# A change to a kernel

A Trainium2 kernel in Tile. Each change is traced through the code before it is run; then its result is given, and at the end why.

## The inputs

From the reference program:

~~~python
D_MODEL = 1024
BATCH = 1
SEQ = 512
DEPTH = 1
POOL_WIDTH = D_MODEL // 2
POOL_GROUPS = 4
POOL_GROUP_WIDTH = POOL_WIDTH // POOL_GROUPS
POOL_WINDOWS = (2, 4, 8, 16)
CONV_WIDTH = D_MODEL // 2
CONV_KERNEL = 31
N_BRANCHES = 2
IN_WIDTH = POOL_WIDTH + 2 * CONV_WIDTH + N_BRANCHES * D_MODEL
PEER_HEADS = 8
PEER_KEY_DIM = 256
PEER_HALF_DIM = PEER_KEY_DIM // 2
N_KEYS = 128
N_EXPERTS = N_KEYS * N_KEYS
PEER_TOPK_HALF = 16
PEER_TOPK = 16
PEER_CHUNK = 128
N_MOD = 6
EPS = 1e-6
kernel_name = "hybrid_pool_conformer_peer_adaln"
_drawn_inputs = setup_inputs
def setup_inputs(seed: int = 0) -> dict:
    key = jax.random.key(seed)
    ks = jax.random.split(key, 24)
    def nrm(k, shape, scale):
        return jax.random.normal(k, shape, jnp.float32) * scale
    def gain(k, shape):
        return 1.0 + 0.05 * jax.random.normal(k, shape, jnp.float32)
    L = DEPTH
    return {
        "x": nrm(ks[0], (BATCH, SEQ, D_MODEL), 1.0),
        "c": nrm(ks[1], (BATCH, D_MODEL), 1.0),
        "ada_w": nrm(ks[2], (L, D_MODEL, N_MOD * D_MODEL), 0.5 * D_MODEL ** -0.5),
        "ada_b": nrm(ks[3], (L, N_MOD * D_MODEL), 0.01),
        "norm1_g": gain(ks[4], (L, D_MODEL)),
        "w_in": nrm(ks[5], (L, D_MODEL, IN_WIDTH), D_MODEL ** -0.5),
        "b_in": nrm(ks[6], (L, IN_WIDTH), 0.01),
        "pool_w": nrm(ks[7], (L, POOL_GROUPS, POOL_GROUP_WIDTH, POOL_GROUP_WIDTH), POOL_GROUP_WIDTH ** -0.5),
        "pool_scale": gain(ks[8], (L, POOL_WIDTH)),
        "pool_up": nrm(ks[9], (L, POOL_WIDTH, D_MODEL), POOL_WIDTH ** -0.5),
        "dw_kernel": nrm(ks[10], (L, CONV_KERNEL, CONV_WIDTH), CONV_KERNEL ** -0.5),
        "dw_bias": nrm(ks[11], (L, CONV_WIDTH), 0.01),
        "conv_ln_g": gain(ks[12], (L, CONV_WIDTH)),
        "conv_ln_b": nrm(ks[13], (L, CONV_WIDTH), 0.01),
        "conv_out": nrm(ks[14], (L, CONV_WIDTH, D_MODEL), CONV_WIDTH ** -0.5),
        "w_out": nrm(ks[15], (L, D_MODEL, D_MODEL), D_MODEL ** -0.5),
        "norm2_g": gain(ks[16], (L, D_MODEL)),
        "w_query": nrm(ks[17], (L, D_MODEL, PEER_HEADS * PEER_KEY_DIM), D_MODEL ** -0.5),
        "sub_keys_1": nrm(ks[18], (L, N_KEYS, PEER_HALF_DIM), PEER_HALF_DIM ** -0.5),
        "sub_keys_2": nrm(ks[19], (L, N_KEYS, PEER_HALF_DIM), PEER_HALF_DIM ** -0.5),
        "expert_u": nrm(ks[20], (L, N_EXPERTS, D_MODEL), D_MODEL ** -0.5),
        "expert_v": nrm(ks[21], (L, N_EXPERTS, D_MODEL), PEER_HEADS ** -0.5),
        "final_g": gain(ks[22], (D_MODEL,)),
    }
def setup_inputs(seed=0):
    import zlib
    import numpy as np
    out = dict(_drawn_inputs(seed))
    spreads = {}
    factors = {'ada_b': 5.793,
     'norm1_g': 4.995,
     'b_in': 32.221,
     'pool_scale': 6.507,
     'dw_bias': 53.14,
     'conv_ln_g': 48.409,
     'conv_ln_b': 64.0,
     'norm2_g': 22.096}
    for name, (base, spread) in spreads.items():
        noise = np.random.default_rng([zlib.crc32(name.encode()), seed]).standard_normal(out[name].shape)
        drawn = base * np.exp(spread * noise) if base else spread * noise
        out[name] = __import__('jax').numpy.asarray(drawn.astype(out[name].dtype))
    for name, factor in factors.items():
        out[name] = (out[name] * factor).astype(out[name].dtype)
    return out
~~~

## The kernel

This version passes the check below.

~~~python
from contextlib import ExitStack
import concourse.bass as bass
import concourse.tile as tile
from concourse import mybir
from concourse.masks import make_identity
F32 = mybir.dt.float32
F16 = mybir.dt.float16
I32 = mybir.dt.int32
U32 = mybir.dt.uint32
AF = mybir.ActivationFunctionType
OP = mybir.AluOpType
AX = mybir.AxisListType
PSUM = bass.MemoryType.PSUM
P = 128
T = 512
D = 1024
NDC = D // P
NH = 8
TOPK = 16
HK = NH * TOPK
NB = 128
NA = T - NB
NTILE = 128
KCONV = 31
EPS = 1e-6
WS = 256.0
IWS = 1.0 / WS
VS = 64.0
GS = 4096.0
TG = 8
TST = 16
NS = 49
LAG, SPEND, DB, HOLD, VX = 3, 1.1, 3, 4, 1
LASTN = 3
XL = 124
GF = 0
GB = 3
TV = 4
SW = 0.9
SWE = 15
WSP = 0.25
ADAB = 3
FU = 3
BUD = 3.9
PL = ()
LNO = (1, 2, 2, 3, 4, 5, 6)
NPC = 6
EO = 0
POOLU = ((1, 1), (1, 2), (1, 3), (1, 5), (1, 7))
XA = 1
UL = 6
PEU = ()
BU, BV = 2.9, 0.7
STAIR = [TOPK // (a + 1) for a in range(TOPK)]
NCAND = sum(STAIR)
STARTS = [sum(STAIR[:a]) for a in range(TOPK)]
COLS = {}
_n = 0
for _name, _w in (("c", 8), ("ada_b", 48), ("norm1_g", 8), ("norm2_g", 8), ("b_in", 28),
                  ("pool_scale", 4), ("dw_bias", 4), ("conv_ln_g", 4), ("conv_ln_b", 4),
                  ("dw_kernel", 4 * KCONV)):
    COLS[_name] = (_n, _w)
    _n += _w
NCOLS = _n
def body(tc, xt, cols, c_row, ada_n, ada_t, win, pool_w, pup, cvo, wout, wq, keys, ut, un, vn, fg, out, dbg=None):
    nc = tc.nc
    V, A, G, PE, SP = nc.vector, nc.scalar, nc.gpsimd, nc.tensor, nc.sync
    es = ExitStack()
    const = es.enter_context(tc.tile_pool(name="const", bufs=1))
    stream = es.enter_context(tc.tile_pool(name="stream", bufs=1))
    dram = es.enter_context(tc.tile_pool(name="dram", bufs=1, space=bass.MemoryType.DRAM))
    ps_s = es.enter_context(tc.tile_pool(name="ps_s", bufs=2, space=PSUM))
    es.enter_context(tc.manual_schedule())
    def dump(name, ap):
        if dbg is not None and name in dbg:
            SP.dma_start(dbg[name], ap)
    def bc_row(ap, n):
        return bass.AP(tensor=ap.tensor, offset=ap.offset, ap=[[0, P], [1, n]])
    colt = const.tile([P, NCOLS], F32, name="colt")
    SP.dma_start(colt, cols)
    def col(name):
        o, w = COLS[name]
        return colt[:, o:o + w]
    ident = const.tile([P, P], F32, name="ident")
    make_identity(nc, ident)
    identh = const.tile([P, P], F16, name="identh")
    V.tensor_copy(identh, ident)
    ones_d = const.tile([P, P], F32, name="ones_d")
    V.memset(ones_d, 1.0 / D)
    ones_c = const.tile([P, P], F32, name="ones_c")
    V.memset(ones_c, 1.0 / 512)
    eps = const.tile([P, 1], F32, name="eps")
    V.memset(eps, EPS)
    warm = const.tile([P, 1], F32, name="warm")
    keyt = const.tile([P, 2, P], F32, name="keyt")
    h2hi = const.tile([P, NDC, T], F16, name="h2hi")
    h2lo = const.tile([P, NDC, T], F16, name="h2lo")
    h2b = const.tile([P, D], F32, name="h2b")
    gate2 = const.tile([P, D], F32, name="gate2")
    x1d = dram.tile([T // P, P, D], F32, name="x1d")
    wd = dram.tile([NA // TST, P, P, TST], F32, name="wd")
    def load_unit(src, bufs=4, pool=None):
        f = (pool or stream).tile([P, 1024], F32, name="unit_f", tag="f32", bufs=bufs)
        SP.dma_start(f, src)
        return f
    def high(f, scale, bufs=4, pool=None):
        hi = (pool or stream).tile([P, 1024], F16, name="unit_hi", tag="hi", bufs=bufs)
        A.activation(hi, f, AF.Copy, scale=scale)
        return hi
    def low(f, hi, scale, bufs=4, pool=None, eng=None):
        lo = (pool or stream).tile([P, 1024], F16, name="unit_lo", tag="lo", bufs=bufs)
        if eng is None:
            V.scalar_tensor_tensor(lo, f, scale, hi, op0=OP.mult, op1=OP.subtract)
        else:
            A.activation(f, f, AF.Copy, scale=scale)
            eng.tensor_tensor(lo, f, hi, op=OP.subtract)
        return hi, lo
    order = [8, 4, 9, 5, 0, 10, 6, 1, 11, 7, 2, 20, 21, 22, 3] + [23 + j for j in range(5)] + [12 + j for j in range(8)]
    units = [win[j] for j in order] + [pup[j] for j in range(4)] + [cvo[j] for j in range(4)]
    units += [wout[j] for j in range(8)] + [wq[j] for j in range(16)] + [ut[j] for j in range(NTILE)]
    loaded, highs, halves, used = {}, {}, {}, [0]
    def run_ahead(n, nl=4, nh=3, ns=2):
        for j in range(n, min(n + nl, len(units))):
            if j not in loaded:
                loaded[j] = load_unit(units[j])
        for j in range(n, min(n + nh, len(units))):
            if j not in highs:
                highs[j] = high(loaded[j], WS)
        for j in range(n, min(n + ns, len(units))):
            if j not in halves:
                halves[j] = low(loaded[j], highs[j], WS, eng=G if j in PL else None)
    def next_unit():
        n = used[0]
        used[0] += 1
        run_ahead(n)
        return halves.pop(n)
    def lows_ahead():
        run_ahead(used[0], nl=0, nh=0, ns=2)
    fill = []
    def spend(us, width=1):
        k = 0
        while us > 0 and fill:
            g = fill[k % min(width, len(fill))]
            try:
                us -= next(g)
                k += 1
            except StopIteration:
                fill.remove(g)
        return us
    def mm3(o, a, b, start, stop):
        PE.matmul(o, a[0], b[0], start=start, stop=False)
        PE.matmul(o, a[0], b[1], start=False, stop=False)
        PE.matmul(o, a[1], b[0], start=False, stop=stop)
    xs_ = ExitStack()
    xp = xs_.enter_context(tc.tile_pool(name="xp", bufs=1, side="right"))
    x_t = xp.tile([P, NDC, T], F32, name="x_t")
    fs = ExitStack()
    front = fs.enter_context(tc.tile_pool(name="front", bufs=1))
    pfs = ExitStack()
    psf = pfs.enter_context(tc.tile_pool(name="psf", bufs=1, space=PSUM))
    def ps():
        return psf.tile([P, 512], F32, name="mm", tag="mm", bufs=4)
    def dense(rhs, p=None):
        hi, lo = next_unit()
        p = ps()
        for k in range(NDC):
            s = slice(k * P, (k + 1) * P)
            mm3(p, (hi[:, s], lo[:, s]), (rhs[0][:, k], rhs[1][:, k]), k == 0, k == NDC - 1)
        return p
    crow = front.tile([P, D], F32, name="crow")
    SP.dma_start(crow, bc_row(c_row, D))
    A.activation(crow, crow, AF.Silu)
    cact = front.tile([P, NDC], F32, name="cact")
    A.activation(cact, col("c"), AF.Silu)
    mods = [const.tile([P, NDC], F32, name=f"mod{b}") for b in range(6)]
    sig = front.tile([P, 16, T], F32, name="sig")
    def load_ada(u):
        f = front.tile([P, D], F32, name="ada_f", tag="ada_f", bufs=ADAB)
        SP.dma_start(f, ada_t[u - 2 * NDC])
        return f
    def modulate(k, acol, scol, r, hi, lo):
        if k < NDC:
            V.scalar_tensor_tensor(sig[:, k], x_t[:, k], acol[:, k:k + 1], r, op0=OP.mult, op1=OP.mult)
            A.activation(hi[:, k], sig[:, k], AF.Identity, bias=scol[:, k:k + 1])
        if k:
            V.scalar_tensor_tensor(lo[:, k - 1], sig[:, k - 1], scol[:, k - 1:k], hi[:, k - 1],
                                   op0=OP.add, op1=OP.subtract)
    def first_units(n, psum, rhs, per_chunk, finish):
        outs = [psum() for _ in range(n)]
        n0 = used[0]
        used[0] += n
        for k in range(NDC + n):
            per_chunk(k)
            for j in range(n):
                c = k - 1 - j
                if 0 <= c < NDC:
                    hi, lo = halves[n0 + j]
                    s = slice(c * P, (c + 1) * P)
                    mm3(outs[j], (hi[:, s], lo[:, s]), (rhs[0][:, c], rhs[1][:, c]), c == 0, c == NDC - 1)
                    if c == NDC - 1:
                        halves[n0 + j] = None
                        finish(j, outs[j])
    yc = front.tile([P, 4, T], F32, name="yc")
    hhi = front.tile([P, NDC, T], F16, name="hhi")
    hlo = front.tile([P, NDC, T], F16, name="hlo")
    shift1, a1 = mods[0], mods[1]
    early = {}
    def start_load(j):
        if j < NDC:
            for b in range(2):
                n = (2 * j + b) % 6
                f = sig[:, 8 + 2 * n:10 + 2 * n] if n < 4 else yc[:, 2 * n - 8:2 * n - 6]
                f = early[b, j] = f.rearrange("p a b -> p (a b)")
                SP.dma_start(f, ada_n[b * NDC + j])
    pn1 = psf.tile([P, 512], F32, name="ssq", tag="st", bufs=2)
    for j in range(XA):
        start_load(j)
    for k in range(NDC):
        SP.dma_start(x_t[:, k], xt[:, k])
        sq = front.tile([P, 512], F32, name="sq", tag="rstd" if k == 0 else "sql", bufs=1 if k == 0 else 4)
        A.activation(sq, x_t[:, k], AF.Square)
        if k == 0:
            sq0 = sq
        elif k < NDC - 1:
            V.tensor_tensor(sq0, sq0, sq, op=OP.add)
    PE.matmul(pn1, ones_d, sq0, start=True, stop=False)
    PE.matmul(pn1, ones_d, sq, start=False, stop=True)
    for j in range(XA, 3):
        start_load(j)
    rstd = front.tile([P, 512], F32, name="rstd")
    A.activation(rstd, pn1, AF.Sqrt, bias=eps)
    b1 = front.tile([P, NDC], F32, name="b1")
    V.scalar_tensor_tensor(b1, col("ada_b")[:, 8:16], 1.0, col("norm1_g"), op0=OP.add, op1=OP.mult)
    pmod = psf.tile([P, 512], F32, name="pmod", tag="st", bufs=2)
    def start_mod(k):
        for b in range(2):
            f = early.pop((b, k))
            if (b, k) in PEU:
                for c in range(NDC):
                    PE.matmul(pmod[:, 2 * k + b:2 * k + b + 1], f[:, c * P:(c + 1) * P], cact[:, c:c + 1],
                              start=(c == 0), stop=(c == NDC - 1))
                mcol[b, k] = pmod[:, 2 * k + b:2 * k + b + 1]
            elif (b, k) in POOLU:
                m = mcol[b, k] = mods[b][:, k:k + 1]
                G.tensor_tensor(f, f, crow, op=OP.mult)
                A.activation(f, f, AF.Copy, accum_out=m)
            else:
                m = mcol[b, k] = mods[b][:, k:k + 1]
                V.scalar_tensor_tensor(f, f, 1.0, crow, op0=OP.mult, op1=OP.mult, accum_out=m)
        start_load(k + 3)
    mcol = {}
    bin_ = col("b_in")
    dwk = front.tile([P, 4 * KCONV], F32, name="dwk")
    V.tensor_scalar(dwk, col("dw_kernel"), IWS, None, op0=OP.mult)
    bws = front.tile([P, 4], F32, name="bws")
    V.tensor_scalar(bws, bin_[:, 4:8], WS, None, op0=OP.mult)
    PADC = KCONV - 1
    pw = front.tile([P, 4, P], F32, name="pw")
    rec = front.tile([P, 4, 16], F32, name="rec")
    for q in range(4):
        for i in range(16):
            G.memset(rec[:, q, i:i + 1], 1.0 / min(i + 1, 2 << q))
    mxhi = front.tile([P, 4, T], F16, name="mxhi")
    mxlo = front.tile([P, 4, T], F16, name="mxlo")
    ychi = front.tile([P, 4, T], F16, name="ychi")
    yclo = front.tile([P, 4, T], F16, name="yclo")
    def conv(q, g):
        y = ps_s.tile([P, 512], F32, name="s_ps", tag="s_ps", bufs=2)
        V.tensor_scalar(y, g[:, 0:T], dwk[:, q * KCONV:q * KCONV + 1], col("dw_bias")[:, q:q + 1],
                        op0=OP.mult, op1=OP.add)
        yield 0.6
        for i in range(1, KCONV):
            V.scalar_tensor_tensor(y, g[:, i:i + T], dwk[:, q * KCONV + i:q * KCONV + i + 1], y,
                                   op0=OP.mult, op1=OP.add)
            yield 0.68
        A.activation(yc[:, q], y, AF.Copy)
    def windows(q, p):
        pt = front.tile([P, 16 + T], F32, name="pt", bufs=2)
        G.memset(pt[:, :16], 0.0)
        A.activation(pt[:, 16:], p, AF.Identity, scale=IWS, bias=bin_[:, q:q + 1])
        cur, step = pt, 1
        while step < (2 << q):
            nx = front.tile([P, 16 + T], F32, name="win%d" % step, tag="pwa" if step in (1, 4) else "pwb", bufs=1)
            if 4 * step <= (2 << q):
                G.memset(nx[:, :16], 0.0)
            G.tensor_tensor(nx[:, 16:], cur[:, 16:], cur[:, 16 - step:16 - step + T], op=OP.add)
            cur, step = nx, 2 * step
        return cur, pt
    def pooled(q, cur, pt):
        df = front.tile([P, T], F32, name="df", tag="df", bufs=2)
        V.scalar_tensor_tensor(df, cur[:, 16:], 0.5 / (1 << q), pt[:, 16:], op0=OP.mult, op1=OP.subtract)
        V.tensor_tensor(df[:, :16], cur[:, 16:32], rec[:, q], op=OP.mult)
        V.tensor_tensor(df[:, :16], df[:, :16], pt[:, 16:32], op=OP.subtract)
        return df
    def pool_map(q, df):
        pm = ps()
        PE.matmul(pm, pw[:, q], df, start=True, stop=True)
        A.activation(mxhi[:, q], pm, AF.Copy, scale=col("pool_scale")[:, q:q + 1])
        V.scalar_tensor_tensor(mxlo[:, q], pm, col("pool_scale")[:, q:q + 1], mxhi[:, q],
                               op0=OP.mult, op1=OP.subtract)
    nada = [2 * NDC]
    adaf = []
    def ada_load():
        if nada[0] < 6 * NDC:
            adaf.append((nada[0], load_ada(nada[0])))
            nada[0] += 1
    def ada_step():
        if adaf:
            u, f = adaf.pop(0)
            b, j = divmod(u, NDC)
            G.tensor_tensor(f, f, crow, op=OP.mult)
            A.activation(f, f, AF.Copy, accum_out=mods[b][:, j:j + 1])
            if j == NDC - 1:
                G.tensor_tensor(mods[b], mods[b], col("ada_b")[:, b * 8:(b + 1) * 8], op=OP.add)
    lnorm = {}
    def ln_mean():
        lnorm["mu"] = psf.tile([P, 512], F32, name="mu", tag="st", bufs=2)
        ys = front.tile([P, 512], F32, name="ys", tag="sql", bufs=4)
        G.tensor_tensor(ys, yc[:, 0], yc[:, 1], op=OP.add)
        G.tensor_tensor(ys, ys, yc[:, 2], op=OP.add)
        lnorm["ys"] = ys
    def ln_mean2():
        PE.matmul(lnorm["mu"], ones_c, lnorm["ys"], start=True, stop=False)
        PE.matmul(lnorm["mu"], ones_c, yc[:, 3], start=False, stop=True)
    def ln_center():
        for q in range(4):
            V.tensor_tensor(yc[:, q], yc[:, q], lnorm["mu"], op=OP.subtract)
        lnorm["sq"] = []
        for q in range(4):
            sq = front.tile([P, 512], F32, name="sql", tag="sql", bufs=4)
            A.activation(sq, yc[:, q], AF.Square)
            lnorm["sq"].append(sq)
            if q in (1, 2):
                G.tensor_tensor(lnorm["sq"][0], lnorm["sq"][0], sq, op=OP.add)
    def ln_var():
        pv = psf.tile([P, 512], F32, name="var", tag="st", bufs=2)
        PE.matmul(pv, ones_c, lnorm["sq"][0], start=True, stop=False)
        PE.matmul(pv, ones_c, lnorm["sq"][3], start=False, stop=True)
        lnorm["r"] = front.tile([P, 512], F32, name="rstdc", tag="rstd")
        A.activation(lnorm["r"], pv, AF.Sqrt, bias=eps)
    def ln_scale():
        V.reciprocal(lnorm["r"], lnorm["r"])
        for q in range(4):
            V.tensor_tensor(yc[:, q], yc[:, q], lnorm["r"], op=OP.mult)
    def ln_silu():
        run_ahead(used[0], nl=3, nh=3, ns=2)
        for q in range(4):
            A.activation(yc[:, q], yc[:, q], AF.Silu, scale=col("conv_ln_g")[:, q:q + 1],
                         bias=col("conv_ln_b")[:, q:q + 1])
            A.activation(ychi[:, q], yc[:, q], AF.Copy)
    def ln_low():
        for q in range(4):
            V.tensor_tensor(yclo[:, q], yc[:, q], ychi[:, q], op=OP.subtract)
    LN = (ln_mean, ln_mean2, ln_center, ln_var, ln_scale, ln_silu, ln_low)
    at = {}
    def after(n, f, *a):
        at.setdefault(n, []).append((f, a))
    gated, wins, dfs = {}, {}, {}
    def do_df(q):
        dfs[q] = pooled(q, *wins[q])
    def do_map(q):
        pool_map(q, dfs[q])
    def start_chunk(k):
        e = max(0, k - NDC) + FU - EO
        run_ahead(0, nl=min(k + 2, FU) if k < 6 else FU + 3, nh=min(k + 1, FU) if k < NDC else e, ns=min(k, FU) if k <= NDC else e)
        if k == 0:
            start_mod(0)
            start_mod(1)
            V.reciprocal(rstd, rstd)
        if k + 2 < NDC:
            start_mod(k + 2)
        if k < NDC:
            s = slice(k, k + 1)
            V.tensor_tensor(shift1[:, s], mcol[0, k], col("ada_b")[:, s], op=OP.add)
            V.scalar_tensor_tensor(a1[:, s], mcol[1, k], col("norm1_g")[:, s], b1[:, s], op0=OP.mult, op1=OP.add)
        if k <= NDC:
            modulate(k, a1, shift1, rstd, hhi, hlo)
        if k == 6:
            ada_load()
            SP.dma_start(pw, pool_w)
            SP.dma_start(keyt, keys)
    def unit_out(n, p):
        j = order[n]
        budget = BUD
        if 8 <= j < 12:
            sg = gated[j - 8] = front.tile([P, T], F32, name="sg", bufs=2)
            A.activation(sg, p, AF.Sigmoid, scale=IWS, bias=bin_[:, j:j + 1])
        elif 4 <= j < 8:
            g = front.tile([P, PADC + T], F32, name="glu", bufs=4)
            G.memset(g[:, :PADC], 0.0)
            V.scalar_tensor_tensor(g[:, PADC:], p, bws[:, j - 4:j - 3], gated[j - 4], op0=OP.add, op1=OP.mult)
            fill.append(conv(j - 4, g))
            budget -= 0.7
        elif j < 4:
            wins[j] = windows(j, p)
            after(n + 2, do_df, j)
            after(n + 4, do_map, j)
        else:
            A.activation(sig[:, j - 12], p, AF.Sigmoid, scale=IWS, bias=bin_[:, j:j + 1])
        if n >= FU:
            lows_ahead()
        for f, a in at.get(n, []):
            f(*a)
            budget -= 0.8
        ada_step()
        ada_load()
        spend(budget, 2)
        if not fill and n > 12 and "c" not in lnorm:
            lnorm["c"] = n
            for k, f in zip(LNO, LN):
                after(n + k, f)
    first_units(FU, ps, (hhi, hlo), start_chunk, unit_out)
    dump("hhi", hhi)
    for n in range(FU, len(order)):
        unit_out(n, dense((hhi, hlo)))
    nu = len(order)
    if fill:
        spend(1e9, 2)
        for f in LN:
            f()
    dump("yc", yc)
    def half(rhs):
        hi, lo = next_unit()
        r = []
        for jj in range(2):
            p = ps()
            for k in range(4):
                s = slice(k * 256 + jj * P, k * 256 + (jj + 1) * P)
                mm3(p, (hi[:, s], lo[:, s]), (rhs[0][:, k], rhs[1][:, k]), k == 0, k == 3)
            r.append(p)
        return r
    for u in range(4):
        for jj, p in enumerate(half((mxhi, mxlo))):
            j = 2 * u + jj
            V.scalar_tensor_tensor(sig[:, j], p, IWS, sig[:, j], op0=OP.mult, op1=OP.mult)
        lows_ahead()
        for f, a in at.get(nu + u, []):
            f(*a)
        ada_step()
        ada_load()
    mghi, mglo = hhi, hlo
    mg_lows = []
    def mg_low(j, m):
        V.tensor_tensor(mglo[:, j], m, mghi[:, j], op=OP.subtract)
    for u in range(4):
        for jj, p in enumerate(half((ychi, yclo))):
            j = 2 * u + jj
            m = front.tile([P, T], F32, name="m", tag="sql", bufs=4)
            V.scalar_tensor_tensor(m, p, IWS, sig[:, 8 + j], op0=OP.mult, op1=OP.mult)
            G.tensor_tensor(m, m, sig[:, j], op=OP.add)
            A.activation(mghi[:, j], m, AF.Copy)
            mg_lows.append((j, m))
            if len(mg_lows) > 1:
                mg_low(*mg_lows.pop(0))
        lows_ahead()
        ada_step()
        ada_load()
    mg_low(*mg_lows.pop(0))
    while adaf or nada[0] < 6 * NDC:
        ada_step()
        ada_load()
    gate1, shift2, a2 = mods[2], mods[3], mods[4]
    V.tensor_scalar(gate1, gate1, IWS, None, op0=OP.mult)
    V.scalar_tensor_tensor(a2, a2, 1.0, col("norm2_g"), op0=OP.add, op1=OP.mult)
    pn2 = psf.tile([P, 512], F32, name="ssq2", tag="st", bufs=2)
    sqs = {}
    A.activation(warm, eps, AF.Sqrt)
    for j in range(NDC):
        p = dense((mghi, mglo))
        V.scalar_tensor_tensor(x_t[:, j], p, gate1[:, j:j + 1], x_t[:, j], op0=OP.mult, op1=OP.add)
        sqs[j] = front.tile([P, 512], F32, name="sq2", tag="sql", bufs=4) if j else yc[:, 0]
        A.activation(sqs[j], x_t[:, j], AF.Square)
        lows_ahead()
        if 0 < j < NDC - 1:
            G.tensor_tensor(sqs[0], sqs[0], sqs[j], op=OP.add)
    PE.matmul(pn2, ones_d, sqs[0], start=True, stop=False)
    PE.matmul(pn2, ones_d, sqs[NDC - 1], start=False, stop=True)
    dump("x1t", x_t)
    rstd2 = front.tile([P, 512], F32, name="rstd2", tag="rstd")
    A.activation(rstd2, pn2, AF.Sqrt, bias=eps)
    V.reciprocal(rstd2, rstd2)
    pfs.close()
    prs = ExitStack()
    psr = prs.enter_context(tc.tile_pool(name="psr", bufs=1, space=PSUM))
    def natural(src, dst, hf):
        p = psr.tile([P, 4, P], F32, name="nat", tag="w", bufs=3)
        for k in range(4):
            src(p[:, k], hf * 4 + k)
        A.activation(dst, p.rearrange("p a b -> p (a b)"), AF.Copy)
    def x1_piece(t, hf):
        xs = sig[:, 8 + 2 * t + hf] if t < 3 else xp.tile([P, 512], F32, name="xs", tag="xs", bufs=2)
        natural(lambda o, k: PE.transpose(o, x_t[:, k, t * P:(t + 1) * P], ident), xs, hf)
        SP.dma_start(x1d[t, :, hf * 512:(hf + 1) * 512], xs)
    pieces = [(x1_piece, (t, hf)) for t in range(4) for hf in range(2)]
    for f, a in pieces[:NPC]:
        f(*a)
    pieces = pieces[NPC:]
    n2 = used[0]
    def second_chunk(k):
        e = max(2, k - NDC + 2)
        run_ahead(n2, nl=min(k + 4, 6), nh=e + 1, ns=e)
        if k <= NDC:
            modulate(k, a2, shift2, rstd2, h2hi, h2lo)
    def q_tile():
        return psr.tile([P, 512], F32, name="q_ps", tag="q", bufs=2)
    firsts = {}
    first_units(2, q_tile, (h2hi, h2lo), second_chunk, firsts.__setitem__)
    fs.close()
    ring = es.enter_context(tc.tile_pool(name="ring", bufs=1, reuse_waits="tile"))
    bsel = es.enter_context(tc.tile_pool(name="bsel", bufs=1, reuse_waits="tile"))
    eidx = bsel.tile([P, HK], I32, name="eidx")
    bgate = bsel.tile([P, HK], F32, name="bgate")
    pre = bsel.tile([P, HK], F32, name="pre")
    rs = ExitStack()
    sel = rs.enter_context(tc.tile_pool(name="sel", bufs=1, reuse_waits="tile"))
    S = {}
    cur = {}
    def u_steps(n):
        while n > 0:
            if not cur:
                cur.update(i=len(S), k=0, w=next_unit(), p=ps_s.tile([P, 512], F32, name="s_ps", tag="s_ps", bufs=2)[:, 0:NA])
            k = cur["k"]
            hi, lo = cur["w"]
            s = slice(k * P, (k + 1) * P)
            mm3(cur["p"], (hi[:, s], lo[:, s]), (h2hi[:, k, NB:], h2lo[:, k, NB:]), k == 0, k == NDC - 1)
            cur["k"] += 1
            n -= 1
            if cur["k"] == UL:
                lows_ahead()
            if cur["k"] == NDC:
                sg = ring.tile([P, NA], F32, name="s_sb", tag="s_sb", bufs=NS)
                A.activation(sg, cur["p"], AF.Gelu_apprx_tanh, scale=IWS)
                S[cur["i"]] = sg
                cur.clear()
    i16 = sel.tile([P, TOPK, NH], F16, name="i16")
    for j in range(TOPK):
        G.memset(i16[:, j], float(j))
    i128 = sel.tile([P, P, TG], F16, name="i128")
    G.iota(i128, pattern=[[1, P], [0, TG]], base=0, channel_multiplier=0,
           allow_small_or_imprecise_dtypes=True)
    vals = [[sel.tile([P, NH, TOPK], F32, name=f"v{t}{s}") for s in range(2)] for t in range(4)]
    idxs = [[sel.tile([P, NH, TOPK], U32, name=f"i{t}{s}") for s in range(2)] for t in range(4)]
    def h2_piece(hf):
        def src(o, k):
            PE.matmul(o, h2hi[:, k, 0:P], identh, start=True, stop=False)
            PE.matmul(o, h2lo[:, k, 0:P], identh, start=False, stop=True)
        natural(src, h2b[:, hf * 512:(hf + 1) * 512], hf)
    gbs = {}
    def gate_bc(hf):
        gbs[hf] = xp.tile([P, 4, P], F32, name="gb", tag="xs", bufs=2)
        for k in range(4):
            A.activation(gbs[hf][:, k], mods[5][:, hf * 4 + k:hf * 4 + k + 1].to_broadcast([P, P]), AF.Copy)
    def gate_piece(hf):
        def src(o, k):
            PE.matmul(o, gbs[hf][:, k % 4], ident, start=True, stop=True)
        natural(src, gate2[:, hf * 512:(hf + 1) * 512], hf)
    pieces += [(f, (hf,)) for f in (h2_piece, gate_bc, gate_piece) for hf in range(2)]
    def top16(ch, sc):
        hd, hf = divmod(ch, 2)
        vi = [(vals[t][hf], idxs[t][hf], wqp.tile([P, P], F32, name="s2", bufs=4)) for t in range(4)]
        for t, (v, ix, s2) in enumerate(vi):
            V.max(v[:, hd, 0:8], sc[:, t])
        for t, (v, ix, s2) in enumerate(vi):
            V.max_index(ix[:, hd, 0:8], v[:, hd, 0:8], sc[:, t])
        for t, (v, ix, s2) in enumerate(vi):
            V.match_replace(s2, v[:, hd, 0:8], sc[:, t], -3.0e38)
        for t, (v, ix, s2) in enumerate(vi):
            V.max(v[:, hd, 8:16], s2)
        for t, (v, ix, s2) in enumerate(vi):
            V.max_index(ix[:, hd, 8:16], v[:, hd, 8:16], s2)
    top = sel.tile([P, 4, NH, TOPK], F32, name="top")
    pos = sel.tile([P, 4, NH, TOPK], U32, name="pos")
    def select(h0, t):
        v1, v2 = [v[:, h0:h0 + 4] for v in vals[t]]
        cand = sel.tile([P, 4, NCAND], F32, name="cand", bufs=2)
        def add(a0, na, nb, o0):
            o = cand[:, :, o0:o0 + na * nb].rearrange("p h (a b) -> p h a b", b=nb)
            V.tensor_tensor(o, v1[:, :, a0:a0 + na].unsqueeze(3).to_broadcast([P, 4, na, nb]),
                            v2[:, :, None, 0:nb].to_broadcast([P, 4, na, nb]), op=OP.add)
        for a in range(5):
            add(a, 1, STAIR[a], STARTS[a])
        add(5, 3, 2, STARTS[5])
        add(8, 8, 1, STARTS[8])
        yield 0.8
        hs = range(4)
        s2 = [sel.tile([P, NCAND], F32, name="c2", bufs=8) for h in hs]
        for h in hs:
            V.max(top[:, t, h0 + h, 0:8], cand[:, h])
        yield 0.5
        for h in hs:
            V.max_index(pos[:, t, h0 + h, 0:8], top[:, t, h0 + h, 0:8], cand[:, h])
        yield 0.5
        for h in hs:
            V.match_replace(s2[h], top[:, t, h0 + h, 0:8], cand[:, h], -3.0e38)
        yield 0.5
        for h in hs:
            V.max(top[:, t, h0 + h, 8:16], s2[h])
        yield 0.5
        for h in hs:
            V.max_index(pos[:, t, h0 + h, 8:16], top[:, t, h0 + h, 8:16], s2[h])
        yield 0.5
    wqs = ExitStack()
    wqp = wqs.enter_context(tc.tile_pool(name="wqp", bufs=1, reuse_waits="tile"))
    qs = {}
    for ch in range(17):
        if ch < 16:
            if ch < 2:
                p = firsts[ch]
            else:
                hi, lo = next_unit()
                p = q_tile()
                for k in range(NDC):
                    s = slice(k * P, (k + 1) * P)
                    mm3(p, (hi[:, s], lo[:, s]), (h2hi[:, k], h2lo[:, k]), k == 0, k == NDC - 1)
                lows_ahead()
                if ch == 15:
                    run_ahead(used[0], nl=4, nh=4, ns=3)
            qs[ch] = wqp.tile([P, 512], F32, name="qs", bufs=2)
            A.activation(qs[ch], p, AF.Copy, scale=IWS)
        if ch:
            p2 = psr.tile([P, 4, P], F32, name="sc_ps", tag="sc", bufs=1)
            for t in range(4):
                PE.matmul(p2[:, t], qs[ch - 1][:, t * P:(t + 1) * P], keyt[:, (ch - 1) % 2], start=True, stop=True)
            sc = wqp.tile([P, 4, P], F32, name="sc", bufs=3)
            A.activation(sc, p2, AF.Copy)
            top16(ch - 1, sc)
        if ch == 8:
            for t in range(4):
                fill.append(select(0, t))
        if ch < SWE:
            spend(SW)
        if pieces:
            f, a = pieces.pop(0)
            f(*a)
    assert not pieces
    dump("h2b", h2b)
    wqs.close()
    xs_.close()
    aT = sel.tile([P, 2, NA], F16, name="aT")
    gT = sel.tile([P, 2, NA], F16, name="gT")
    gL = sel.tile([P, NA], F32, name="gL")
    ss_ = ExitStack()
    sel2 = ss_.enter_context(tc.tile_pool(name="sel2", bufs=1, side="right", reuse_waits="tile"))
    def tree_sum(x, n):
        while n > 1:
            h = n // 2
            V.tensor_tensor(x[:, 0:h], x[:, 0:h], x[:, n - h:n], op=OP.add)
            n = n - h
            yield 0.07 + n * HK / 1024 * 0.55
    late = []
    slot = 0
    ex = sel2.tile([P, 4, NH, TOPK], F32, name="ex")
    sm = sel2.tile([P, 4, NH], F32, name="sm")
    gt = sel2.tile([P, 4, HK], F32, name="gt")
    def softmax():
        tv = top.rearrange("p t h k -> p (t h) k")
        V.tensor_tensor(ex.rearrange("p t h k -> p (t h) k"), tv, tv[:, :, 0:1].to_broadcast([P, 4 * NH, TOPK]),
                        op=OP.subtract)
        late.append((exps, (), slot))
        yield 0.6
    def exps():
        A.activation(ex, ex, AF.Exp)
        fill.insert(0, gates())
    def gates():
        sv = sm.rearrange("p t h -> p (t h)")
        V.tensor_reduce(sv, ex.rearrange("p t h k -> p (t h) k"), axis=AX.X, op=OP.add)
        V.reciprocal(sv, sv)
        yield 0.9
        for t in range(4):
            o = bgate if t == 0 else gt[:, t]
            V.tensor_tensor(o.rearrange("p (k h) -> p k h", h=NH), ex[:, t].rearrange("p h k -> p k h"),
                            sm[:, t, None, :].to_broadcast([P, TOPK, NH]), op=OP.mult)
            done.add(t)
            yield 0.2
    done = set()
    def decode(t, sel2):
        pf = sel2.tile([P, HK], F16, name="pf", bufs=2 if t else 1)
        V.tensor_copy(pf.rearrange("p (k h) -> p k h", h=NH), pos[:, t].rearrange("p h k -> p k h"))
        ge = sel2.tile([P, 15, HK], F16, name="ge", tag="ge", bufs=DB if t else 1)
        yield 0.2
        for j in range(15):
            V.tensor_scalar(ge[:, j], pf, float(STARTS[j + 1]), 64.0 + STAIR[j], op0=OP.is_ge, op1=OP.mult)
            if j % 5 == 4:
                yield 0.5
        yield from tree_sum(ge, 15)
        gi = sel2.tile([P, HK], I32, name="gi", bufs=2 if t else 1)
        ra = sel2.tile([P, 2, HK], F16, name="ra", bufs=2 if t else 1)
        V.tensor_copy(gi, ge[:, 0])
        yield 0.15
        V.tensor_single_scalar(gi, gi, 6, op=OP.arith_shift_right)
        yield 0.15
        V.tensor_copy(ra[:, 0], gi)
        yield 0.15
        V.scalar_tensor_tensor(pf, ra[:, 0], 64.0, pf, op0=OP.mult, op1=OP.add)
        yield 0.2
        V.tensor_tensor(ra[:, 1], pf, ge[:, 0], op=OP.subtract)
        yield 0.15
        it = sel2.tile([P, 2, HK], F16, name="it", bufs=3 if t else 1)
        for s in range(2):
            ixh = sel2.tile([P, TOPK, NH], F16, name="ixh", bufs=2 if t else 1)
            V.tensor_copy(ixh, idxs[t][s].rearrange("p h a -> p a h"))
            eq = sel2.tile([P, TOPK, HK], F16, name="eq", tag="ge", bufs=DB if t else 1)
            V.tensor_tensor(eq.rearrange("p a (k h) -> p a k h", h=NH),
                            ra[:, s].rearrange("p (k h) -> p k h", h=NH)[:, None].to_broadcast([P, TOPK, TOPK, NH]),
                            i16[:, :, None, :].to_broadcast([P, TOPK, TOPK, NH]), op=OP.is_equal)
            yield 1.3
            V.tensor_tensor(eq.rearrange("p a (k h) -> p a k h", h=NH),
                            eq.rearrange("p a (k h) -> p a k h", h=NH),
                            ixh[:, :, None, :].to_broadcast([P, TOPK, TOPK, NH]), op=OP.mult)
            yield 1.2
            yield from tree_sum(eq, TOPK)
            V.tensor_copy(it[:, s], eq[:, 0])
            yield 0.1
        if t == 0:
            ef = sel2.tile([P, HK], F32, name="ef", bufs=1)
            V.scalar_tensor_tensor(ef, it[:, 0], 128.0, it[:, 1], op0=OP.mult, op1=OP.add)
            V.tensor_copy(eidx, ef)
            dump("eidx", eidx)
            dump("bgate", bgate)
            return
        late.append((turn, (t, it), slot))
    def turn(t, it):
        c0 = (t - 1) * P
        assert t in done
        for s in range(2):
            pt_ = psr.tile([P, P], F16, name="tp", tag="q", bufs=2)
            PE.transpose(pt_, it[:, s], identh)
            A.activation(aT[:, s, c0:c0 + P], pt_, AF.Copy)
        pt_ = psr.tile([P, P], F32, name="tpg", tag="sc", bufs=1)
        PE.transpose(pt_, gt[:, t], ident)
        A.activation(gT[:, 0, c0:c0 + P], pt_, AF.Copy, scale=GS)
        V.scalar_tensor_tensor(gL[:, c0:c0 + P], pt_, GS, gT[:, 0, c0:c0 + P], op0=OP.mult, op1=OP.subtract)
        A.activation(gT[:, 1, c0:c0 + P], gL[:, c0:c0 + P], AF.Copy)
    def one_hots(g):
        t0 = g * TG
        o1, o2, oh = [wpool.tile([P, P, TG], F16, name=n, bufs=2) for n in ("o1", "o2", "oh")]
        ol = wpool.tile([P, P, TV], F16, name="ol", bufs=2)
        la = wpool.tile([P, TG - TV, P], F16, name="la", bufs=2)
        def bc(ap, n=TG):
            return ap[:, None, t0:t0 + n].to_broadcast([P, P, n])
        V.tensor_tensor(o2, bc(aT[:, 1]), i128, op=OP.is_equal)
        V.tensor_tensor(o1, bc(aT[:, 0]), i128, op=OP.is_equal)
        V.tensor_tensor(oh, o2, bc(gT[:, 0]), op=OP.mult)
        V.tensor_tensor(ol, o2[:, :, 0:TV], bc(gT[:, 1], TV), op=OP.mult)
        return o1, o2, oh, ol, la
    def lows(g, o):
        t0 = g * TG
        for t in range(TV, TG):
            A.activation(o[4][:, t - TV], o[1][:, :, t], AF.Copy, scale=gL[:, t0 + t:t0 + t + 1])
    wst = [None]
    def w_build(g, o):
        o1, o2, oh, ol, la = o
        t0 = g * TG
        if t0 % TST == 0:
            wst[0] = wpool.tile([P, P, TST], F32, name="wst", bufs=2)
        for q in range(TG // 4):
            p = psr.tile([P, 4, P], F32, name="w_ps", tag="w", bufs=3)
            for j in range(4):
                t = q * 4 + j
                PE.matmul(p[:, j], oh[:, :, t], o1[:, :, t], start=True, stop=False)
                PE.matmul(p[:, j], ol[:, :, t] if t < TV else la[:, t - TV], o1[:, :, t], start=False, stop=True)
            c = t0 % TST + q * 4
            A.activation(wst[0][:, :, c:c + 4].rearrange("p i t -> p t i"), p, AF.Copy, scale=1.0 / GS)
        if (t0 + TG) % TST == 0:
            SP.dma_start(wd[t0 // TST], wst[0])
    def selection():
        for t in range(4):
            yield from select(4, t)
        yield from softmax()
        fill.append(decodes(1, 3))
        fill.append(decodes(2))
    def decodes(*ts):
        for t in ts:
            yield from decode(t, sel2)
    fill.append(selection())
    slot = 0
    while fill or late:
        u_steps(4)
        slot += 1
        while late and late[0][2] + LAG <= slot:
            f, a, _ = late.pop(0)
            f(*a)
        if slot > 1:
            spend(SPEND, 2)
    ss_.close()
    fill.append(decode(0, sel))
    ws_ = ExitStack()
    wpool = ws_.enter_context(tc.tile_pool(name="wpool", bufs=1, side="right", reuse_waits="tile"))
    NG = NA // TG
    hots = one_hots(0)
    owed = 0.0
    lows(0, hots)
    left = [max(0, (NS - HOLD - len(S)) * NDC)]
    for g in range(NG):
        nxt = one_hots(g + 1) if g + 1 < NG else None
        n = left[0] // (NG - g)
        left[0] -= n
        u_steps(n)
        w_build(g, hots)
        if nxt:
            lows(g + 1, nxt)
        owed = spend(owed + WSP)
        hots = nxt
    assert not fill
    u_steps((NS - len(S)) * NDC - cur.get("k", 0))
    ws_.close()
    rs.close()
    prs.close()
    main = es.enter_context(tc.tile_pool(name="main", bufs=1, reuse_waits="tile"))
    psv = es.enter_context(tc.tile_pool(name="psv", bufs=1, space=PSUM))
    bw = main.tile([P, HK], F32, name="bw")
    bacc = main.tile([P, D], F32, name="bacc")
    acc = [[psv.tile([P, 512], F32, name=f"acc{t}{h}") for h in range(2)] for t in range(NA // P)]
    W8 = 8
    NBUF = 4
    def gather(n):
        t = main.tile([P, D], F32, name="gat", tag="gat", bufs=NBUF)
        k = n % HK
        G.indirect_dma_start(out=t, out_offset=None, in_=un if n < HK else vn,
                             in_offset=bass.IndirectOffsetOnAxis(ap=eidx[:, k:k + 1], axis=0))
        return t
    gat = {}
    def b_step(n):
        for m in range(n, min(n + NBUF, 2 * HK)):
            if m not in gat:
                gat[m] = gather(m)
        t = gat.pop(n)
        gat[n] = None
        if n < HK:
            V.scalar_tensor_tensor(t, t, 1.0, h2b, op0=OP.mult, op1=OP.mult, accum_out=pre[:, n:n + 1])
            return
        k = n - HK
        if k == 0:
            A.activation(bw, pre, AF.Gelu_apprx_tanh)
            V.tensor_tensor(bw, bw, bgate, op=OP.mult)
            V.tensor_scalar(bacc, t, bw[:, 0:1], None, op0=OP.mult)
        else:
            V.scalar_tensor_tensor(bacc, t, bw[:, k:k + 1], bacc, op0=OP.mult, op1=OP.add)
    vl, vs, gs, wr = {}, {}, {}, {}
    def v_ahead(i, nl, ns):
        own = len(S) < NTILE or i == 0
        if not own:
            nl, ns = nl + VX, ns + VX
        kw = dict(bufs=2, pool=main) if own else {}
        kh = dict(bufs=3, pool=main) if own else {}
        for j in range(i, min(i + nl, NTILE)):
            if j not in vl:
                vl[j] = load_unit(vn[j * P:(j + 1) * P, :], **kw)
        for j in range(i, min(i + ns, NTILE)):
            if j not in vs:
                vs[j] = low(vl[j], high(vl[j], VS, **kh), VS, **kh)
    def w_load(b):
        if b < NTILE // W8 and b not in wr:
            wr[b] = main.tile([P, NA // TST, W8, TST], F32, name="wr", bufs=2)
            SP.dma_start(wr[b].rearrange("p c i t -> p c (i t)"),
                         wd[:, :, b * W8:(b + 1) * W8, :].rearrange("c p i t -> p c (i t)"))
    def g_tile(i):
        if i >= NTILE:
            return
        g = main.tile([P, NA], F32, name="g", bufs=2)
        V.tensor_tensor(g.rearrange("p (c t) -> p c t", t=TST), S[i].rearrange("p (c t) -> p c t", t=TST),
                        wr[i // W8][:, :, i % W8, :], op=OP.mult)
        ghi = main.tile([P, NA], F16, name="ghi", bufs=GB)
        glo = main.tile([P, NA], F16, name="glo", bufs=GB)
        A.activation(ghi, g, AF.Copy)
        V.tensor_tensor(glo, g, ghi, op=OP.subtract)
        gs[i] = ghi, glo
    def rows_out(t):
        x = xr[t]
        E = G if t == 0 else V
        y = main.tile([P, D], F32, name="y", tag="gat", bufs=NBUF)
        sq = main.tile([P, D], F32, name="ysq", tag="gat", bufs=NBUF)
        r = main.tile([P, 2], F32, name="rsd", bufs=2)
        hs = [slice(h * 512, (h + 1) * 512) for h in range(2)]
        for h in range(2):
            if t == 0:
                E.tensor_tensor(y[:, hs[h]], bacc[:, hs[h]], gate2[:, hs[h]], op=OP.mult)
            else:
                V.scalar_tensor_tensor(y[:, hs[h]], acc[t - 1][h], 1.0 / VS, gate2[:, hs[h]], op0=OP.mult, op1=OP.mult)
            E.tensor_tensor(y[:, hs[h]], y[:, hs[h]], x[:, hs[h]], op=OP.add)
            A.activation(sq[:, hs[h]], y[:, hs[h]], AF.Square, accum_out=r[:, h:h + 1])
            E.tensor_tensor(y[:, hs[h]], y[:, hs[h]], fgt[:, hs[h]], op=OP.mult)
        E.tensor_tensor(r[:, 0:1], r[:, 0:1], r[:, 1:2], op=OP.add)
        A.activation(r[:, 0:1], r[:, 0:1], AF.Sqrt, scale=1.0 / D, bias=eps)
        V.reciprocal(r[:, 0:1], r[:, 0:1])
        A.activation(y[:, hs[0]], y[:, hs[0]], AF.Copy, scale=r[:, 0:1])
        if t == 0:
            A.activation(y[:, hs[1]], y[:, hs[1]], AF.Copy, scale=r[:, 0:1])
        else:
            V.tensor_scalar(y[:, hs[1]], y[:, hs[1]], r[:, 0:1], None, op0=OP.mult)
        for h in range(2):
            SP.dma_start(out[t * P:(t + 1) * P, hs[h]], y[:, hs[h]])
    v_ahead(0, 2, 2)
    w_load(0)
    w_load(1)
    g_tile(0)
    g_tile(1)
    def v_mul(i, t, st, sp, halves=(0, 1)):
        vhi, vlo = vs[i]
        ghi, glo = gs[i]
        ts_ = slice(t * P, (t + 1) * P)
        for h in halves:
            PE.matmul(acc[t][h], ghi[:, ts_], vhi[:, h * 512:(h + 1) * 512], start=st, stop=False)
            PE.matmul(acc[t][h], ghi[:, ts_], vlo[:, h * 512:(h + 1) * 512], start=False, stop=False)
        for h in halves:
            PE.matmul(acc[t][h], glo[:, ts_], vhi[:, h * 512:(h + 1) * 512], start=False, stop=sp)
    bn, due = 0, 0.0
    for i in range(NTILE - LASTN):
        due += BU if len(S) < NTILE else BV
        if len(S) < NTILE:
            u_steps(NDC)
        v_ahead(i, 3, 2)
        if i % W8 == 0 and i:
            w_load(i // W8 + 1)
        g_tile(i + 2)
        for t in range(NA // P):
            v_mul(i, t, i == 0, False)
        vs[i] = gs[i] = None
        while bn < min(int(due), 2 * HK):
            b_step(bn)
            bn += 1
        if i == XL:
            fgt = main.tile([P, D], F32, name="fgt", tag="f32", bufs=2)
            SP.dma_start(fgt, bc_row(fg, D))
            xr = {0: main.tile([P, D], F32, name="xr", tag="f32", bufs=2)}
            SP.dma_start(xr[0], x1d[0])
    while bn < 2 * HK:
        b_step(bn)
        bn += 1
    for t in (1, 2, 3):
        xr[t] = load_unit(x1d[t])
    i = NTILE - LASTN
    v_ahead(i, LASTN, LASTN)
    for j in range(i, NTILE):
        if j not in gs:
            g_tile(j)
    rows_out(0)
    for t in range(NA // P):
        for h in range(2):
            for j in range(i, NTILE):
                v_mul(j, t, False, j == NTILE - 1, (h,))
        rows_out(t + 1)
    es.close()
def layouts(inputs):
    import numpy as np
    a = {k: np.asarray(v) for k, v in inputs.items()}
    def colv(v):
        return v.reshape(-1, P).T
    def lhs_units(w):
        n = w.shape[1] // P
        return w.reshape(NDC, P, n, P).transpose(2, 1, 0, 3).reshape(n, P, D)
    def half_units(w):
        return w.reshape(4, P, 4, 256).transpose(2, 1, 0, 3).reshape(4, P, D)
    nat, tra = lhs_units(a["ada_w"][0][:, :2 * D]), a["ada_w"][0][:, :2 * D].T.reshape(2 * NDC, P, D)
    cols = {n: colv(a[n].reshape(-1)) for n in ("c", "ada_b", "norm1_g", "norm2_g", "b_in", "pool_scale",
                                                "dw_bias", "conv_ln_g", "conv_ln_b")}
    cols["dw_kernel"] = a["dw_kernel"][0].reshape(KCONV, 4, P).transpose(2, 1, 0).reshape(P, 4 * KCONV)
    d = {
        "xt": a["x"][0].T.reshape(NDC, P, T).transpose(1, 0, 2),
        "cols": np.concatenate([cols[n] for n in COLS], axis=1),
        "c_row": a["c"].reshape(1, D),
        "ada_n": np.stack([nat[b * NDC + k] if (b, k) in PEU else tra[b * NDC + k]
                           for b in range(2) for k in range(NDC)]),
        "ada_t": a["ada_w"][0][:, 2 * D:].T.reshape(4 * NDC, P, D),
        "win": lhs_units(a["w_in"][0]),
        "pool_w": a["pool_w"][0].transpose(1, 0, 2),
        "pup": half_units(a["pool_up"][0]),
        "cvo": half_units(a["conv_out"][0]),
        "wout": lhs_units(a["w_out"][0]),
        "wq": lhs_units(a["w_query"][0]),
        "keys": np.stack([a["sub_keys_1"][0].T, a["sub_keys_2"][0].T], axis=1),
        "ut": a["expert_u"][0].reshape(NTILE, P, NDC, P).transpose(0, 3, 2, 1).reshape(NTILE, P, D),
        "un": a["expert_u"][0],
        "vn": a["expert_v"][0],
        "fg": a["final_g"].reshape(1, D),
    }
    return {k: np.ascontiguousarray(v) for k, v in d.items()}
def kernel(**inputs):
    import concourse.bacc as bacc
    from concourse.bass_utils import run_bass_kernel_spmd
    arrays = layouts(inputs)
    nc = bacc.Bacc("TRN2", target_bir_lowering=False, num_devices=1)
    aps = {k: nc.dram_tensor(k, v.shape, mybir.dt.from_np(v.dtype), kind="ExternalInput").ap()
           for k, v in arrays.items()}
    out = nc.dram_tensor("out", (T, D), F32, kind="ExternalOutput").ap()
    with tile.TileContext(nc, schedule_with_timeline_sim=True) as tc:
        body(tc, out=out, **aps)
    r = run_bass_kernel_spmd(nc, [arrays], core_ids=[0])
    return r.results[0]["out"].reshape(1, T, D)
~~~

## The check

Each version is built for the chip and then run in the instruction-level simulator with its race detector on. The run must end, and the outputs must be finite and agree with the reference within bounds. A version can fail by a data race, a semaphore race, a deadlock, NaN or inf, wrong values, a read of memory that it has not written, or a refusal by the build. The simulator fills memory that was never written with NaN and refuses most reads of bytes that still belong to an earlier tile. Tile gives a tile its slot at its first write; tiles of one tag take their slots in the order in which the code first writes them, while other ready work may be reordered; a deadlock over slots is found when the kernel is built.

## Change 1, to the kernel above

~~~diff
--- before.py
+++ after.py
@@ -865,30 +865,33 @@
         A.activation(ghi, g, AF.Copy)
         V.tensor_tensor(glo, g, ghi, op=OP.subtract)
         gs[i] = ghi, glo
+    hs = [slice(h * 512, (h + 1) * 512) for h in range(2)]
+    rows = {}
+    def rows_half(t, h):
+        if h == 0:
+            rows[t] = (main.tile([P, D], F32, name="y", tag="gat", bufs=NBUF),
+                       main.tile([P, D], mybir.dt.bfloat16, name="ysq", tag="hi", bufs=3),
+                       main.tile([P, D], F32, name="yfg", tag="gat", bufs=NBUF),
+                       main.tile([P, 2], F32, name="rsd", bufs=2))
+        y, sq, z, r = (a[:, hs[h]] if a.shape[1] == D else a[:, h:h + 1] for a in rows[t])
+        E = V if t else G
+        if t == 0:
+            E.tensor_tensor(y, bacc[:, hs[h]], gate2[:, hs[h]], op=OP.mult)
+        else:
+            V.scalar_tensor_tensor(y, acc[t - 1][h], 1.0 / VS, gate2[:, hs[h]], op0=OP.mult, op1=OP.mult)
+        E.tensor_tensor(y, y, xr[t][:, hs[h]], op=OP.add)
+        A.activation(sq, y, AF.Square, accum_out=r)
+        E.tensor_tensor(z, y, fgt[:, hs[h]], op=OP.mult)
     def rows_out(t):
-        x = xr[t]
-        E = G if t == 0 else V
-        y = main.tile([P, D], F32, name="y", tag="gat", bufs=NBUF)
-        sq = main.tile([P, D], F32, name="ysq", tag="gat", bufs=NBUF)
-        r = main.tile([P, 2], F32, name="rsd", bufs=2)
-        hs = [slice(h * 512, (h + 1) * 512) for h in range(2)]
-        for h in range(2):
-            if t == 0:
-                E.tensor_tensor(y[:, hs[h]], bacc[:, hs[h]], gate2[:, hs[h]], op=OP.mult)
-            else:
-                V.scalar_tensor_tensor(y[:, hs[h]], acc[t - 1][h], 1.0 / VS, gate2[:, hs[h]], op0=OP.mult, op1=OP.mult)
-            E.tensor_tensor(y[:, hs[h]], y[:, hs[h]], x[:, hs[h]], op=OP.add)
-            A.activation(sq[:, hs[h]], y[:, hs[h]], AF.Square, accum_out=r[:, h:h + 1])
-            E.tensor_tensor(y[:, hs[h]], y[:, hs[h]], fgt[:, hs[h]], op=OP.mult)
-        E.tensor_tensor(r[:, 0:1], r[:, 0:1], r[:, 1:2], op=OP.add)
+        y, _, z, r = rows[t]
+        V.tensor_tensor(r[:, 0:1], r[:, 0:1], r[:, 1:2], op=OP.add)
         A.activation(r[:, 0:1], r[:, 0:1], AF.Sqrt, scale=1.0 / D, bias=eps)
         V.reciprocal(r[:, 0:1], r[:, 0:1])
-        A.activation(y[:, hs[0]], y[:, hs[0]], AF.Copy, scale=r[:, 0:1])
-        if t == 0:
-            A.activation(y[:, hs[1]], y[:, hs[1]], AF.Copy, scale=r[:, 0:1])
-        else:
-            V.tensor_scalar(y[:, hs[1]], y[:, hs[1]], r[:, 0:1], None, op0=OP.mult)
         for h in range(2):
+            if t == 3 and h == 1:
+                V.tensor_scalar(y[:, hs[h]], z[:, hs[h]], r[:, 0:1], None, op0=OP.mult)
+            else:
+                A.activation(y[:, hs[h]], z[:, hs[h]], AF.Copy, scale=r[:, 0:1])
             SP.dma_start(out[t * P:(t + 1) * P, hs[h]], y[:, hs[h]])
     v_ahead(0, 2, 2)
     w_load(0)
@@ -934,12 +937,16 @@
     for j in range(i, NTILE):
         if j not in gs:
             g_tile(j)
-    rows_out(0)
+    for h in range(2):
+        rows_half(0, h)
     for t in range(NA // P):
         for h in range(2):
             for j in range(i, NTILE):
                 v_mul(j, t, False, j == NTILE - 1, (h,))
-        rows_out(t + 1)
+        rows_half(t + 1, 0)
+        rows_out(t)
+        rows_half(t + 1, 1)
+    rows_out(NA // P)
     es.close()
 def layouts(inputs):
     import numpy as np
~~~

### Trace

1. The diff, hunk by hunk.
- Hunk 1a: `rows_out` is split. New `hs`, `rows` and `rows_half(t, h)`. At `h == 0` it allocates `y` (f32, tag `gat`, 4 slots), `ysq` (now bf16, tag `hi`, `bufs=3`, pool `main`), new `yfg` (f32, tag `gat`) and `rsd` (`bufs=2`). It reads `bacc`, `acc[t - 1][h]` in PSUM, `gate2`, `xr[t]`, `fgt`.
- Hunk 1b: `rows_out(t)` adds the two sums on VectorE for every `t`, scales `z` into `y`, and stores each half.
- Hunk 2: the tail order becomes both halves of row 0, then per `t` the matmuls, `rows_half(t + 1, 0)`, `rows_out(t)`, `rows_half(t + 1, 1)`, and last `rows_out(3)`.

2. Names. Does the body-level `hs` clash with `hs = range(4)` in `select`? That one is assigned inside `select` and stays local. `xr` and `fgt` are bound at `i == XL` (124, the last trip of `range(125)`), and `xr[1..3]` follow the loop, before the first `rows_half`. The selector `a.shape[1] == D` gives [128, 512] halves of `y`, `ysq`, `yfg` and column `h` of `rsd`, whose second dimension is 2.

3. Writers before readers, in code order.
- `rows_half(0, 0)` and `rows_half(0, 1)` write y0, sq0, z0 and both columns of r0.
- Trip t = 0: `rows_half(1, 0)` writes half 0 of row 1. `rows_out(0)` reads r0 columns 0 and 1 and both halves of z0, all written above. `rows_half(1, 1)` completes row 1.
- Trip t = 1: `rows_out(1)` reads row 1, completed at the end of trip 0.
- Trip t = 2: `rows_out(2)` reads row 2, completed in trip 1. `rows_half(3, 1)` precedes `rows_out(3)`.
- `acc[t][h]`: both `h` groups get `stop` at j = 127 before `rows_half(t + 1, 0)` reads `acc[t][0]`.
Every read has its writer earlier under the same tile, and Tile draws the waits.

4. Values. Before: out = (y · fgt) · r. Now `z = y * fgt` and `y = z * r`, the same product. The overwrite of `y` in `rows_out` follows the Square and the `z` multiply that read it, which Tile tracks as write after read. The sum of squares: does the bf16 `sq` degrade it? The Trainium skill, "ScalarE activation tables: per-element evaluation and per-set limits", states that the accumulator adds the fp32 results along the free dimension and that the accumulator output works with bf16 or fp32 operands. `r` stays fp32. Even rounded terms would err by about 2^-9 each and average out over 1024. `sq` has no reader, so its precision matters nowhere else.

5. Operand legality. GpSimd runs only for `t == 0`, on `bacc`, `gate2`, `xr[0]`, `fgt`, `y`, `z`, all in SBUF. The VectorE `scalar_tensor_tensor` has one PSUM input, `acc`, beside `gate2` in SBUF. `sq` is bf16 in SBUF, so the 4-byte write rule of PSUM does not apply. `A.activation(y, z, AF.Copy, scale=r[:, 0:1])` takes a [128, 1] fp32 pointer scale. Whether the builder tests the dtype of `out` beside `accum_out` is not in the printed lines; the accumulator itself is the fp32 `r`.

6. Tag `gat`, 4 slots. The 256 gathers are all consumed by `b_step` before the tail (`while bn < 2 * HK`). First writes in code order: y0, z0, y1, z1, then y2, z2, y3, z3.
- y0, z0, y1, z1 fill the four slots by the end of `rows_half(1, 0)`. They wait only on gathers whose readers come earlier.
- y2 is first written in `rows_half(2, 0)`, trip 1. y0 is released after its two stores and z0 after the two Copy activations, all in `rows_out(0)` of trip 0.
- y3 and z3 are first written in trip 2 and need y1 and z1, released by `rows_out(1)` in trip 1.
At `rows_half(t + 1, 0)` the live tiles are y_t, z_t, y_{t+1}, z_{t+1}: exactly four. Each releasing instruction stands earlier in program order than the write that needs the slot, so even under `manual_schedule` no cycle forms.

7. Tag `rsd`, 2 slots. r0 and r1 take both. r2 is first written by the Square in `rows_half(2, 0)`; the last readers of r0 are the Copy activations of `rows_out(0)`, earlier on ScalarE. r3 needs r1, last read in `rows_out(1)` one trip before. Two slots suffice.

8. Tag `hi` in `main`, 3 slots. Who else holds it? `v_ahead` uses `pool=main` only while `own = len(S) < NTILE or i == 0`. `S` holds 49 entries at the start of the main loop and gains one per trip through `u_steps(NDC)`, so it reaches 128 in trip 78, before that trip's `v_ahead`. With `ns = 2`, trip 77 is the last to make a `main` high, for j = 78. Its readers are the matmuls of `v_mul(78, ...)` and the low, long before the tail. The highs for j = 125, 126, 127, which the tail matmuls read, come from `stream` with `bufs=4`. Could `ysq` wait on those? They live in another pool, so it cannot. The size matches: [128, 1024] at 2 bytes is 2048 bytes for both f16 and bf16, and `bufs=3` equals `kh`. sq0, sq1, sq2 take the three slots. sq3 is first written in `rows_half(3, 0)`, and sq0 is last touched in `rows_half(0, 1)`, far earlier on the same ScalarE queue.

9. Engine neighbours. VectorE in trip 0: three ops of `rows_half(1, 0)`, the r0 add, the reciprocal after the ScalarE Sqrt, three ops of `rows_half(1, 1)`. ScalarE: Square (1, 0), Sqrt r0, two Copies, Square (1, 1). The r0 add waits on the Squares of row 0, which depend on GpSimd work issued earlier. Each cross wait points backward in program order. `rows_half(0, *)` on GpSimd follows the last gather on that queue and waits for VectorE's last `bacc` update, also earlier.

10. Other slots and banks. `xr[1..3]` are loaded in `stream` tag `f32` in unchanged order; their reads stay in the tail, and no later `f32` tile waits on them, since trip 124 already covered j up to 127 with `nl = 4`. `fgt` and `xr[0]` hold the two `main` `f32` slots as before. The six `acc` tiles are [128, 512] fp32, one bank each, so VectorE reading `acc[t][*]` meets TensorE writing `acc[t + 1][*]` in different banks. Space does not grow: the same tags keep the same sizes. The eight stores cover disjoint blocks of `out`.

11. Weighing. No certain fault was found. The riskiest new access is the first write of y2 into a full `gat` ring; it is closed by `rows_out(t)` standing in the trip before `rows_half(t + 2, 0)`, with its `SP.dma_start(out[...], y[:, hs[h]])` releasing y0. Next is the bf16 `ysq` under tag `hi`, closed by equal byte size and by the tail highs living in `stream`. A builder objection to the bf16 output is the residual risk. The forecast is a pass.

Verdict before the run: it passes the check (chance of passing: 84 in 100).

### Result

The version passed the check.

## Why change 1 passed

A near version deadlocked:

~~~text
DeadlockException: Deadlock detected!
Tile yfg_14913 (needed by I-14918, InstTensorTensor from kernel.py::884) is waiting for a slot of tag 'gat' of pool 'main' (bufs=4); all of that tag's slots are held by y_14881, y_14911, yfg_14883, ysq_14912.
If the tiles on a line above must be live at the same time, raise bufs= for their tag or give some of them another tag.
  line 993, in kernel: with tile.TileContext(nc, schedule_with_timeline_sim=True) as tc:
~~~

From that version to this one:

~~~diff
--- before.py
+++ after.py
@@ -871,5 +871,5 @@
         if h == 0:
             rows[t] = (main.tile([P, D], F32, name="y", tag="gat", bufs=NBUF),
-                       main.tile([P, D], F32, name="ysq", tag="gat", bufs=NBUF),
+                       main.tile([P, D], mybir.dt.bfloat16, name="ysq", tag="hi", bufs=3),
                        main.tile([P, D], F32, name="yfg", tag="gat", bufs=NBUF),
                        main.tile([P, 2], F32, name="rsd", bufs=2))
~~~

The tightest place is the slot count of tag `gat` (`NBUF = 4`) in the tail. `rows_half(t + 1, 0)` now stands before `rows_out(t)`, so two rows are live at once, and row `t` frees `y` and `yfg` only in `rows_out(t)`. The rule comes from the code and the message: the tiles of one tag that are live together may not outnumber `bufs`. With `name="ysq", tag="hi", bufs=3`, a row takes two `gat` slots and two rows take 2 × 2 = 4, the whole ring.

The near version had `name="ysq", tag="gat", bufs=NBUF`, three tiles a row. Row 0 takes three slots, the next `y` the fourth, the next `ysq` the slot of the first `ysq`, which has no reader. The next `yfg` is a fifth live tile. The message shows this: `yfg_14913` waits while `y_14881`, `yfg_14883`, `y_14911` and `ysq_14912` hold the slots; these are likely rows 0 and 1, and the last release was likely held behind the waiting instruction. The build gave no program. The kernel before the change also had `ysq` under `gat`, but had no `yfg` and finished each row inside `rows_out`: two tiles a row.

Tag `hi` of `main` has free slots of 2048 bytes a partition, its last f16 tile being for j = 78. The chip: not run.

The trace in hindsight. Step 6 decided it: it counted y_t, z_t, y_{t+1}, z_{t+1} as exactly four live `gat` tiles. Step 8 closed the new home of `ysq`; 49 + 79 = 128 in trip 78 and j = 78 recount correctly.

Step 10 holds: in trip 124 `nl` is 3 + `VX` = 4, so `vl[127]` is loaded there, before `xr[1]` to `xr[3]`. These take the slots of `vl[124]` to `vl[126]`, whose halves are made by trip 124, and no later `f32` tile of `stream` follows them.

Step 5 rested on unprinted builder lines for the bf16 output beside `accum_out`; the pass settles that for the build and the simulator.

To carry over. When a change starts the next row's tiles before the step that releases the current row's, count per tag the tiles live at that point, write-only scratch tiles included, and compare the count with `bufs`.
